# A change to a kernel

A Trainium2 kernel in Tile. Each change is traced through the code before it is run; then its result is given, and at the end why.

## The inputs

From the reference program:

~~~python
D_MODEL = 1024
BATCH = 1
SEQ = 512
DEPTH = 2
N_META = 16
D_ATTN = 512
D_REC = 512
D_MIX = D_ATTN + D_REC
ATTN_HEADS = 4
ATTN_HEAD_DIM = 64
V_HEAD_DIM = 2 * ATTN_HEAD_DIM
ROPE_DIM = ATTN_HEAD_DIM // 4
ROPE_THETA = 500000.0
REC_BLOCKS = 8
REC_BLOCK_DIM = D_REC // REC_BLOCKS
CONV_WIDTH = 4
LRU_C = 8.0
D_FF = -(-8 * D_MODEL // (3 * 256)) * 256
Q_BLOCK = 128
EPS = 1e-6
N_IN = 3 * D_ATTN + 2 * D_REC
CHUNK = 64
QBLOCK = 128
MIX_WIDTH = D_MODEL
HEAD_DIM = 64
CONV_WIDTH_2 = MIX_WIDTH // 4
CONV_K = 3
ATT_WIDTH = (MIX_WIDTH - CONV_WIDTH_2) // 2
DSA_HEADS = ATT_WIDTH // HEAD_DIM
CHK_HEADS = ATT_WIDTH // HEAD_DIM
ROPE_DIM_2 = HEAD_DIM // 4
IDX_HEADS = 8
IDX_DIM = 32
IDX_ROPE_DIM = IDX_DIM // 4
TOPK_MAX = 256
BAND_CHUNKS = 8
REL_CLIP = 128
REL_SIZE = (CHUNK - 1) + REL_CLIP + 1
MEM_LEN = 256
MEM_HEADS = 4
MEM_HEAD_DIM = D_MODEL // MEM_HEADS
D_FF_2 = 4 * D_MODEL
LN_EPS = 1e-5
ALPHA = (2.0 * DEPTH) ** 0.25
BETA = (8.0 * DEPTH) ** -0.25
def setup_inputs(seed=0):
    out = dict(first_inputs(seed))
    for name, value in second_inputs(seed + 1).items():
        if name != "x":
            out[name + "_2"] = value
    return out
def setup_inputs(seed=0):
    import zlib
    import numpy as np
    out = dict(_drawn_inputs(seed))
    spreads = {}
    factors = {'q_norm_g': 3.429, 'k_norm_g': 3.094, 'lambda_q2': 2.729, 'b_rg': 8.0, 'b_ig': 8.0}
    for name, (base, spread) in spreads.items():
        noise = np.random.default_rng([zlib.crc32(name.encode()), seed]).standard_normal(out[name].shape)
        drawn = base * np.exp(spread * noise) if base else spread * noise
        out[name] = __import__('jax').numpy.asarray(drawn.astype(out[name].dtype))
    for name, factor in factors.items():
        out[name] = (out[name] * factor).astype(out[name].dtype)
    return out
~~~

## The kernel

This version passes the check below. Parts that the changes do not touch are left out, as marked.

~~~python
import itertools
import math
from contextlib import ExitStack
import concourse.bass as bass
import concourse.tile as tile
from concourse import mybir
from concourse._compat import with_exitstack
F32 = mybir.dt.float32
F32R = mybir.dt.float32r
BF = mybir.dt.bfloat16
I32 = mybir.dt.int32
AF = mybir.ActivationFunctionType
OP = mybir.AluOpType
AX = mybir.AxisListType
D = 1024
S = 512
NM = 16
T = S + NM
FF1 = 2816
FF2 = 4096
SWAP = [i + 8 if i < 8 else i - 8 if i < 16 else i for i in range(32)]
G_MIX, G_FFN, QG, KG, SUB, CW, CB, BRG, BIG, LRU, RECG, LAM = 0, 8, 16, 17, 18, 19, 35, 39, 43, 47, 51, 55
N_PAR1 = 59
C_ID, C_BLK, C_MASK = 0, 128, 130
C_COS = C_MASK + 240
C_SIN = C_COS + T
C_INV = C_SIN + T
N_CST = C_INV + 4
LN_G, LN_B, CW2 = 0, 24, 48
N_PAR2 = 54
ALPHA = 4.0 ** 0.25
TWO_PI = (6.28125, float.fromhex("0x1.fb4p-10"), 2 * math.pi - 6.28125 - float.fromhex("0x1.fb4p-10"))
SWAP4 = [i + 4 if i < 4 else i - 4 if i < 8 else i for i in range(32)]
RSQRT = (0.7235756368277992, -0.8286977591370136, 0.7162484347877347, -0.6910104446405826)
LOW = -1e30
TAKEN = -3e38
@with_exitstack
def both_blocks(ctx: ExitStack, tc: tile.TileContext, xT, cst, par1, w1in, w1out, w1gu, w1dn, wgate,
                memT, pos, par2, rel, w2in, w2mix, w2mq, w2mkv, w2mo, w2f1, w2f2, out):
    nc = tc.nc
    consts = ctx.enter_context(tc.tile_pool(name="consts", bufs=1))
    wpool = ctx.enter_context(tc.tile_pool(name="w", bufs=1))
    res = ctx.enter_context(tc.tile_pool(name="res", bufs=1))
    psum = ctx.enter_context(tc.tile_pool(name="psum", bufs=1, space=bass.MemoryType.PSUM))
    BANKS = {"mm": 3, "sc": 2, "tr": 1, "av": 1, "bc": 1}
    EXTRA = {"mix1": None, "ff1": None, "mix2": "tr", "cross": "tr", "ff2": None}
    extra, turns = None, {}
    ALL = [(0, 264), (264, 528)]
    REAL = [(16, 528)]
    h = []
    for k in range(8):
        h.append(res.tile([128, T], F32, name=f"h{k}"))
    cs = consts.tile([128, C_COS], F32)
    ct = consts.tile([128, N_CST - C_COS], F32)
    xa = [(res.tile([128, T], F32R, name=f"xh{k}"), res.tile([128, T], F32R, name=f"xl{k}")) for k in range(8)]
    ident = cs[:, C_ID:C_ID + 128]
    blk = cs[:, C_BLK:C_BLK + 2]
    ones = consts.tile([128, 128], F32)
    nc.vector.memset(ones, 1.0 / D)
    one2 = consts.tile([128, 2], F32)
    nc.vector.memset(one2, 1.0)
    ident_b = consts.tile([128, 128], BF)
    mask_b = consts.tile([128, 240], BF)
    cos1, sin1 = ct[:, :T], ct[:, T:2 * T]
    inv = ct[:, 2 * T:]
    def f(ap):
        return ap.bitcast(F32)
    def weight(src, kt=8):
        raw = wpool.tile([128, 8, 128], F32, name="wraw", bufs=3)
        nc.sync.dma_start(raw[:, :kt], src)
        hi = wpool.tile([128, 8, 128], F32R, name="whi", bufs=3)
        nc.scalar.copy(hi[:, :kt], raw[:, :kt])
        lo = wpool.tile([128, 8, 128], F32R, name="wlo", bufs=3)
        nc.vector.tensor_sub(lo[:, :kt], raw[:, :kt], f(hi[:, :kt]))
        return hi, lo
    def mm3(ps, wh, wl, xh, xl, first, last):
        nc.tensor.matmul(ps, wh, xh, start=first, stop=False)
        nc.tensor.matmul(ps, wh, xl, start=False, stop=False)
        nc.tensor.matmul(ps, wl, xh, start=False, stop=last)
    def bank(name):
        n = turns[name] = turns.get(name, 0) + 1
        if name == extra and n % (BANKS[name] + 1) == 0:
            name = "bc"
        return psum.tile([128, 512], F32, name=name, bufs=BANKS[name])
    def share(part):
        nonlocal extra
        extra = EXTRA[part]
    def proj(w, xs, spans):
        got = []
        for a, b in spans:
            ps = bank("mm")
            for k, (xh, xl) in enumerate(xs):
                mm3(ps[:, :b - a], w[0][:, k], w[1][:, k], xh[:, a:b], xl[:, a:b], k == 0, k == len(xs) - 1)
            got.append((ps[:, :b - a], a, b))
        return got
    def split(hi, lo, x):
        nc.scalar.copy(hi, x)
        nc.vector.tensor_sub(lo, x, f(hi))
    def pieces(p, hi, lo, scale):
        nc.scalar.activation(hi, p, AF.Copy, scale=scale)
        nc.vector.scalar_tensor_tensor(lo, p, scale, f(hi), op0=OP.mult, op1=OP.subtract)
    def rsqrt(pool, v, rows, n):
        y = pool.tile([128, 16], F32, name="nwy", bufs=3)
        t = pool.tile([128, 16], F32, name="nwt", bufs=3)
        v, y, t = v[:rows, :n], y[:rows, :n], t[:rows, :n]
        nc.vector.tensor_scalar(y.bitcast(I32), v.bitcast(I32), -0.5, 1597463007.0, op0=OP.mult, op1=OP.add)
        u = pool.tile([128, 16], F32, name="nwu", bufs=3)[:rows, :n]
# ... lines 108 to 115 left out
    def rnorm(pool, xs, a, b, rhs, n, eps):
        c = rhs.shape[1]
        ch = 88 if (b - a) % 88 == 0 else 128
        J = (b - a) // ch
        ps = bank("av")
        for j in range(J):
            for e, x in enumerate(xs):
                nc.tensor.matmul(ps[:ch, 2 * j:2 * j + 2], x[:, a + ch * j:a + ch * j + ch], rhs[:, :2], start=e == 0,
                                 stop=e == len(xs) - 1)
        v = pool.tile([128, 16], F32, name="nwv", bufs=3)
        nc.vector.tensor_scalar(v[:ch, :2 * J], ps[:ch, :2 * J], 1.0 / n, eps, op0=OP.mult, op1=OP.add)
        y = rsqrt(pool, v, ch, 2 * J)
        got = []
        per = J if J * ch <= 512 else J // 2
        if rhs is blk:
            rep = pool.tile([128, 12, 64], F32, name="nrep", bufs=1)
            nc.scalar.copy(rep[:ch, :2 * J], y[:, :, None].to_broadcast([ch, 2 * J, 64]))
        for j0 in range(0, J, per):
            ps = bank("bc")
            for j in range(j0, j0 + per):
                src = rep[:ch, 2 * j:2 * j + 2].rearrange("p a b -> p (a b)") if rhs is blk else \
                    y[:, 2 * j:2 * j + 1].to_broadcast([ch, 128])
                nc.tensor.transpose(ps[:, ch * (j - j0):ch * (j - j0 + 1)], src, ident[:ch, :ch])
            got.append((ps[:, :ch * per], a + ch * j0, a + ch * (j0 + per)))
        return got
    def sumsq(pool, tiles, a, b):
        acc = pool.tile([128, T], F32, name="ss_acc", bufs=1)
        sq = pool.tile([128, T], F32, name="ss_sq", bufs=1)
        for i, t in enumerate(tiles):
            o = sq if i else acc
            nc.gpsimd.tensor_mul(o[:, a:b], t[:, a:b], t[:, a:b])
            if i:
                nc.gpsimd.tensor_add(acc[:, a:b], acc[:, a:b], sq[:, a:b])
        return [acc]
    WOUT = ((0, 1, 2, 3, 4, 5, 6, 7),)
    PAIRS, HEAD = 4, (4, 2, 3)
    TOPK = (1, 2, 3)
    STEPS2 = ('H', 'I', 'i1', 'i2', 'i3', 'Q1', 'Q0', 'Q2', 'C0', 'd0', 'A00', 'C1', 'A01', 'p', 'A10', 'A11', 'C2', 'v0', 'd2', 'v1', 'p', 'p', 'd3', 'A20', 'd1', 'A21')
    STEPS1 = ("q01", "a0", "q2", "a1", "g01", "q3", "a2", "g2", "a3", "g3")
    QROWS = [(0, 16)] + [(16 + 128 * i, 144 + 128 * i) for i in range(4)]
    KEYS = [128, 256, 384, 512, 528]
    for l in range(2):
        share("mix1")
        lam_init = 0.8 - 0.6 * math.exp(-0.3 * l)
        late = REAL if l == 1 else ALL
        l0 = late[0][0]
        with ExitStack() as lay:
            small = lay.enter_context(tc.tile_pool(name="small", bufs=1))
            par = small.tile([128, N_PAR1], F32)
            nc.sync.dma_start(par, par1[l])
            def col(c):
                return par[:, c:c + 1]
            def prep(gain, a, b):
                for k in range(8):
                    hi, lo = xa[k]
                    nc.scalar.activation(hi[:, a:b], h[k][:, a:b], AF.Copy, scale=col(gain + k))
                    nc.vector.scalar_tensor_tensor(lo[:, a:b], h[k][:, a:b], col(gain + k), f(hi[:, a:b]),
                                                   op0=OP.mult, op1=OP.subtract)
            w0 = None
            if l == 0:
                w0 = weight(w1in[l, 12])
                for k in range(8):
                    nc.sync.dma_start(h[k], xT[k])
# ... lines 179 to 182 left out
            if l == 0:
                with tc.tile_pool(name="first", bufs=1) as fp:
                    acc = fp.tile([128, T], F32)
                    for k in range(8):
                        sq = fp.tile([128, T], F32, name="sq", bufs=3)
                        nc.scalar.activation(sq if k else acc, h[k], AF.Square)
                        if k:
                            nc.vector.tensor_add(acc, acc, sq)
                    rows = rnorm(small, [acc], 0, T, one2, D, 1e-6)
            else:
                rows = rnorm(small, sumsq(small, h, 0, T), 0, T, one2, D, 1e-6)
            rbc = small.tile([128, T], F32, name="rbc", bufs=1)
            for p, a, b in rows:
                nc.scalar.copy(rbc[:, a:b], p)
            lt = small.tile([128, 8], F32)
# ... lines 198 to 200 left out
            nc.tensor.matmul(ps[:, :2], ones, lt[:, 0:2], start=True, stop=True)
            nc.scalar.activation(lt[:, 2:4], ps[:, :2], AF.Exp, scale=float(D))
            nc.vector.tensor_sub(lt[:, 4:5], lt[:, 3:4], lt[:, 2:3])
            nc.vector.tensor_scalar(lt[:, 5:6], lt[:, 4:5], -lam_init, None, op0=OP.add)
            neglam = lt[:, 5:6]
            gs = small.tile([128, 10], F32)
# ... lines 207 to 209 left out
            lc = small.tile([128, 9, 4], F32)
            L = par[:, LRU:LRU + 4]
            nc.scalar.activation(lc[:, 0], L, AF.Abs)
            nc.scalar.activation(lc[:, 1], lc[:, 0], AF.Exp, scale=-1.0)
            nc.vector.tensor_scalar(lc[:, 2], lc[:, 1], 2.0, None, op0=OP.add)
            nc.vector.reciprocal(lc[:, 2], lc[:, 2])
# ... lines 216 to 226 left out
            with ExitStack() as mixer:
                actb = mixer.enter_context(tc.tile_pool(name="actb", bufs=1))
                at = mixer.enter_context(tc.tile_pool(name="at", bufs=1))
                with ExitStack() as recs:
                    rec = recs.enter_context(tc.tile_pool(name="rec", bufs=1, side="right"))
                    wg = wpool.tile([128, 8, 128], F32, name="wraw", bufs=3)
                    nc.sync.dma_start(wg, wgate[l])
                    wgh = rec.tile([128, 8, 128], F32R)
                    wgl = rec.tile([128, 8, 128], F32R)
# ... lines 236 to 239 left out
                    for i in range(4):
                        w = weight(w1in[l, 12 + i]) if i or w0 is None else w0
                        xr = rec.tile([128, T + 3], F32, name="xr", bufs=1)
                        nc.gpsimd.memset(xr[:, 0:3], 0.0)
                        for p, a, b in proj(w, xa, ALL):
                            nc.vector.tensor_mul(xr[:, 3 + a:3 + b], p, rbc[:, a:b])
                        xc = rec.tile([128, T], F32, name="xc", bufs=1)
                        nc.scalar.activation(xc, xr[:, 3:], AF.Identity, bias=col(CB + i), scale=col(CW + 12 + i))
                        for j in range(3):
                            nc.vector.scalar_tensor_tensor(xc, xr[:, j:j + T], col(CW + 4 * j + i), xc,
                                                           op0=OP.mult, op1=OP.add)
                        xch = rec.tile([128, T], F32R, name="xch", bufs=1)
                        xcl = rec.tile([128, T], F32R, name="xcl", bufs=1)
                        split(xch, xcl, xc)
                        rg = rec.tile([128, T], F32, name="rg", bufs=1)
                        ig = rec.tile([128, T], F32, name="ig", bufs=1)
                        for gi, g in enumerate((rg, ig)):
                            for a, b in ALL:
                                ps = bank("sc")
                                mm3(ps[:, :b - a], wgh[:, 4 * gi + i], wgl[:, 4 * gi + i], xch[:, a:b], xcl[:, a:b],
                                    True, True)
                                nc.scalar.activation(g[:, a:b], ps[:, :b - a], AF.Tanh, scale=0.5,
                                                     bias=gs[:, 2 + 4 * gi + i:3 + 4 * gi + i])
                        nc.vector.scalar_tensor_tensor(ig, ig, 1.0, xc, op0=OP.add, op1=OP.mult)
                        d = rec.tile([128, T], F32, name="d", bufs=1)
                        nc.scalar.activation(d, rg, AF.Tanh, scale=lc[:, 7, i:i + 1], bias=lc[:, 7, i:i + 1])
                        nc.scalar.activation(rg, rg, AF.Exp, scale=lc[:, 8, i:i + 1], bias=lc[:, 8, i:i + 1])
                        nc.vector.scalar_tensor_tensor(rg, rg, 1.0, d, op0=OP.add, op1=OP.mult)
                        nc.vector.scalar_tensor_tensor(d, rg, 2.0, rg, op0=OP.add, op1=OP.mult)
# ... lines 269 to 273 left out
                        hh = at.tile([128, T], F32, name=f"hh{i}", bufs=1)
# ... lines 275 to 277 left out
                odd = odds.enter_context(tc.tile_pool(name="odd", bufs=1, side="right"))
                heads, mix = {}, [None] * 8
                def qkv(hd):
                    pool = at if hd % 2 == 0 else odd
                    qs = pool.tile([128, 2, T], F32R, name="qs", bufs=1)
                    k1 = pool.tile([128, 2, T], F32R, name="k1", bufs=1)
                    k2 = pool.tile([128, 2, T], F32R, name="k2", bufs=1)
                    for m, gain, spans in ((4 + hd, col(KG), ALL), (hd, gs[:, 0:1], late)):
                        w = weight(w1in[l, m])
                        raw = at.tile([128, T], F32, name="raw", bufs=3)
                        sq = at.tile([128, T], F32, name="sq", bufs=1)
# ... lines 289 to 298 left out
                        hi = at.tile([128, T], F32R, name="nh", bufs=1)
                        lo = at.tile([128, T], F32R, name="nl", bufs=1)
                        split(hi[:, a0:b0], lo[:, a0:b0], raw[:, a0:b0])
                        for e in range(2):
                            r = slice(64 * e, 64 * e + 64)
                            if m < 4:
                                dst = ((qs, 0, hi), (qs, 64, lo))
                            else:
                                dst = ((k1, 0, hi), (k1, 64, hi), (k2, 0, lo), (k2, 64, lo))
                            for t, o, src in dst:
                                nc.sync.dma_start(f(t[o:o + 64, e, a0:b0]), f(src[r, a0:b0]))
                    w = weight(w1in[l, 8 + hd])
                    raw = at.tile([128, T], F32, name="raw", bufs=3)
                    for p, a, b in proj(w, xa, ALL):
                        nc.vector.tensor_mul(raw[:, a:b], p, rbc[:, a:b])
                    vh = pool.tile([128, 5, 128], F32R, name="vh", bufs=1)
                    vl = pool.tile([128, 5, 128], F32R, name="vl", bufs=1)
# ... lines 316 to 326 left out
                def attend1(hd):
                    qs, k1, k2, vh, vl = heads[hd]
                    oT = at.tile([128, T], F32, name="oT", bufs=1)
                    sq = at.tile([128, T], F32, name="osq", bufs=1)
                    for grp in range(2):
                        tiles = ((0, 1, 2) if l == 0 else (1, 2)) if grp == 0 else (3, 4)
                        g0, g1 = QROWS[tiles[0]][0], QROWS[tiles[-1]][1]
                        kts = tiles[-1] + 1
                        ath = at.tile([128, 5, 272], F32R, name="ath", bufs=1)
                        atl = at.tile([128, 5, 272], F32R, name="atl", bufs=1)
# ... lines 337 to 339 left out
                        for i in tiles:
                            q0, q1 = QROWS[i]
                            n = q1 - q0
                            nk = KEYS[i]
                            cut = [(0, max(nk, 256))] if nk <= 512 else [(0, 272), (272, nk)]
                            pr = []
                            st = at.tile([128, 12], F32, name="st", bufs=3)
                            for c in range(2):
                                p = at.tile([128, T], F32, name="p", bufs=3)
                                o = 6 * c
                                pss = []
                                for e, (a, b) in enumerate(cut):
# ... lines 352 to 357 left out
                                    nc.tensor.matmul(ps[:n, :b - a], qs[:, c, q0:q1], k2[:, c, a:b], start=False, stop=True)
                                    nc.vector.tensor_reduce(st[:n, o + e:o + e + 1], ps[:n, :min(b, q1) - a], axis=AX.X,
                                                            op=OP.max, negate=True)
                                    pss.append((ps, a, min(b, nk)))
                                mx = st[:n, o:o + 1]
                                if len(pss) == 2:
                                    mx = st[:n, o + 2:o + 3]
                                    nc.vector.tensor_tensor(mx, st[:n, o:o + 1], st[:n, o + 1:o + 2], OP.min)
                                for e, (ps, a, b) in enumerate(pss):
                                    nc.scalar.activation(p[:n, a:b], ps[:n, :b - a], AF.Exp, bias=mx,
                                                         accum_out=st[:n, o + 3 + e:o + 4 + e])
                                if len(pss) == 2:
                                    nc.vector.tensor_add(st[:n, o + 3:o + 4], st[:n, o + 3:o + 4], st[:n, o + 4:o + 5])
                                nc.vector.reciprocal(st[:n, o + 5:o + 6], st[:n, o + 3:o + 4])
                                pr.append(p)
                            nc.vector.tensor_scalar(st[:n, 11:12], st[:n, 11:12], neglam[:n], None, op0=OP.mult)
                            nc.scalar.activation(pr[1][:n, :nk], pr[1][:n, :nk], AF.Copy, scale=st[:n, 11:12])
                            nc.vector.scalar_tensor_tensor(pr[0][:n, :nk], pr[0][:n, :nk], st[:n, 5:6], pr[1][:n, :nk],
                                                           op0=OP.mult, op1=OP.add)
                            z = q0 - g0
                            full = nk // 128
                            ps = bank("tr")
                            for j in range(full):
                                nc.tensor.transpose(ps[:, 128 * j:128 * j + n], pr[0][:n, 128 * j:128 * j + 128], ident[:n, :n])
                            p3 = ps.rearrange("p (j c) -> p j c", j=4)[:, :full, :n]
                            split(ath[:, :full, z:z + n], atl[:, :full, z:z + n], p3)
                            if nk > 512:
                                ps = bank("tr")
                                nc.tensor.transpose(ps[:16, :n], pr[0][:n, 512:528], ident)
# ... lines 387 to 389 left out
                        for j in range(kts):
                            e = g - 256 if j else 0
                            mm3(ps[:, e:g], vh[:, j], vl[:, j], ath[:, j, e:g], atl[:, j, e:g], j == 0, j == kts - 1)
                        nc.vector.tensor_copy(oT[:, g0:g1], ps[:, :g])
# ... lines 394 to 396 left out
                    hi = actb.tile([128, T], F32R, name=f"bh{hd}")
                    lo = actb.tile([128, T], F32R, name=f"bl{hd}")
                    split(hi[:, l0:], lo[:, l0:], oT[:, l0:])
                    mix[hd] = hi, lo
                def gate(hd):
                    w = weight(w1in[l, 16 + hd])
                    gt = at.tile([128, T], F32, name="raw", bufs=3)
                    for p, a, b in proj(w, xa, late):
                        nc.vector.tensor_mul(gt[:, a:b], p, rbc[:, a:b])
                    nc.scalar.activation(gt[:, l0:], gt[:, l0:], AF.Gelu_apprx_tanh)
                    nc.vector.tensor_mul(hs[hd][:, l0:], hs[hd][:, l0:], gt[:, l0:])
                def recout():
                    rows = rnorm(small, sumsq(small, hs, l0, T), l0, T, one2, 512, 1e-6)
                    t2 = [at.tile([128, 2, T], F32R, name=n, bufs=1) for n in ("qs", "k1", "k2")]
                    t1 = [at.tile([128, 5, 128], F32R, name=n, bufs=1).rearrange("p a b -> p (a b)") for n in ("vh", "vl")]
                    spare = [t[:, e] for t in t2 for e in range(2)] + t1
                    for i in range(4):
                        for p, a, b in rows:
                            nc.vector.scalar_tensor_tensor(hs[i][:, a:b], hs[i][:, a:b], col(RECG + i), p, op0=OP.mult, op1=OP.mult)
                        hi, lo = spare[2 * i], spare[2 * i + 1]
                        split(hi[:, l0:T], lo[:, l0:T], hs[i][:, l0:])
                        mix[4 + i] = hi, lo
                def w_out(ks):
                    for m in range(8):
                        w = weight(w1out[l, m])
                        for a, b in late:
                            ps = bank("mm")
                            for k in ks:
                                mm3(ps[:, :b - a], w[0][:, k], w[1][:, k], mix[k][0][:, a:b], mix[k][1][:, a:b], k == ks[0],
                                    k == ks[-1])
                            nc.vector.tensor_add(h[m][:, a:b], h[m][:, a:b], ps[:, :b - a])
                for step in STEPS1:
                    for c in step[1:]:
                        {"q": qkv, "a": attend1, "g": gate}[step[0]](int(c))
                recout()
                for ks in WOUT:
                    w_out(ks)
                odds.close()
            with ExitStack() as ffn:
                share("ff1")
                ff = ffn.enter_context(tc.tile_pool(name="ff", bufs=1))
                prep(G_FFN, l0, T)
                r2 = small.tile([128, T], F32, name="rbc", bufs=1)
# ... lines 440 to 442 left out
                for nf in (8, 7, 7):
                    ys = []
                    for i in range(nf):
                        wg_ = weight(w1gu[l, 2 * (f0 + i)])
                        sg = ff.tile([128, T], F32, name="sg", bufs=3)
# ... lines 448 to 451 left out
                        su = ff.tile([128, T], F32, name="su", bufs=3)
# ... lines 453 to 455 left out
                        hi = ff.tile([128, T], F32R, name=f"yh{i}")
                        lo = ff.tile([128, T], F32R, name=f"yl{i}")
# ... lines 458 to 464 left out
    FULL = [(0, S)]
    HALF = [(0, 256), (256, 512)]
    QT = [(128 * i, 128 * i + 128) for i in range(4)]
    x2 = [(hi[:, :S], lo[:, :S]) for hi, lo in xa]
    def X(k, a, b):
        return h[k][:, NM + a:NM + b]
    def products(ms, spans, w, xs, evac, after=None):
        ws = {}
        for sp in spans:
            for m in ms:
                if m not in ws:
                    ws[m] = weight(w(m))
                for p, a, b in proj(ws[m], xs, [sp]):
                    evac(m, p, a, b)
            if after:
                after(*sp)
    def phase(nm, w, xs, evac, head=0, tail=0, after=None):
        products(range(head), HALF, w, xs, evac)
        for m in range(head, nm - tail):
            products([m], FULL, w, xs, evac)
        products(range(nm - tail, nm), HALF, w, xs, evac, after)
    with ExitStack() as blk2:
        sm = blk2.enter_context(tc.tile_pool(name="sm", bufs=1))
        tabs = []
        with tc.tile_pool(name="tab", bufs=1) as tb:
            halfpi = tb.tile([128, 1], F32)
            nc.vector.memset(halfpi, math.pi / 2)
            pi = tb.tile([128, S], I32)
            nc.sync.dma_start(pi, bass.AP(tensor=pos.tensor, offset=pos.offset, ap=[[0, 128], [1, S]]))
            pf = tb.tile([128, S], F32)
            nc.vector.tensor_copy(pf, pi)
            for n in range(2):
                ang = tb.tile([128, S], F32, name="ang")
                tn = tb.tile([128, S], F32, name="tn")
                if n:
                    co = sm.tile([128, S], F32, name="co")
                    si = sm.tile([128, S], F32, name="si")
                else:
                    co, si = cos1[:, :S], sin1[:, :S]
                nc.vector.tensor_scalar(ang, pf, inv[:, 2 * n:2 * n + 1], None, op0=OP.mult)
# ... lines 505 to 511 left out
                nc.scalar.activation(ang, ang, AF.Abs)
                nc.scalar.activation(co, ang, AF.Sin, bias=halfpi, scale=-1.0)
                tabs.append((co, si))
        def parts(pool, name, shape=None, **kw):
            return (pool.tile(shape or [128, S], F32R, name=name + "h", **kw),
                    pool.tile(shape or [128, S], F32R, name=name + "l", **kw))
        def rope(p, a, b, tab, swap):
            co, si = tab
            t = sm.tile([128, S], F32, name="rt", bufs=1)
            u = sm.tile([128, S], F32, name="ru", bufs=1)
            nc.vector.stream_shuffle(t[:, a:b], p, swap)
            nc.vector.tensor_mul(u[:, a:b], p, co[:, a:b])
            nc.gpsimd.tensor_mul(t[:, a:b], t[:, a:b], si[:, a:b])
            nc.vector.tensor_add(u[:, a:b], u[:, a:b], t[:, a:b])
            return u[:, a:b]
        class Norm:
            def __init__(self, pool, g, b, xs, store=False):
                self.pool, self.g, self.b, self.xs, self.store = pool, g, b, xs, store
                self.acc = pool.tile([128, S], F32, name="acc")
            def add(self, m, p, a, b, first=True, last=True):
                if first:
                    nc.vector.scalar_tensor_tensor(X(m, a, b), X(m, a, b), ALPHA, p, op0=OP.mult, op1=OP.add)
                else:
                    nc.vector.tensor_add(X(m, a, b), X(m, a, b), p)
                if last:
                    if m == 0:
                        nc.gpsimd.tensor_copy(self.acc[:, a:b], X(m, a, b))
                    else:
                        nc.gpsimd.tensor_add(self.acc[:, a:b], self.acc[:, a:b], X(m, a, b))
            def finish(self, a, b):
# ... lines 542 to 545 left out
                for k in range(8):
                    nc.vector.tensor_sub(X(k, a, b), X(k, a, b), mu)
                    sq = self.pool.tile([128, 256], F32, name=f"nsq{k}")
                    nc.scalar.activation(sq, X(k, a, b), AF.Square)
                    if k % 2 and k < 2 * PAIRS:
                        nc.gpsimd.tensor_add(sq, sq, pairs.pop())
                    pairs.append(sq)
# ... lines 553 to 568 left out
        for l in range(2):
            par = sm.tile([128, N_PAR2], F32, name="par2", bufs=2)
# ... lines 571 to 573 left out
            mixp = keep.enter_context(tc.tile_pool(name="mixp", bufs=1, side="right"))
            mixb = parts(mixp, "mb", [128, 6, S])
            mix = [None, None] + [(mixb[0][:, k], mixb[1][:, k]) for k in range(6)]
            with ExitStack() as mixer:
                mx = mixer.enter_context(tc.tile_pool(name="mx", bufs=1))
                dq = mx.tile([128, 6, S], F32R, name="dq")
                dk = parts(mx, "dk")
                dvv = parts(mx, "dvv", [128, 4, 128])
                iw = mx.tile([128, 4, 8], F32, name="iw")
                sc = [mx.tile([128, QT[i][1]], F32, name=f"isc{i}") for i in range(4)]
                nc.gpsimd.memset(sc[0][:, :128], 0.0)
                nc.gpsimd.memset(sc[0][:64, 64:128], LOW)
                idxs = ExitStack()
                idx = idxs.enter_context(tc.tile_pool(name="idx", bufs=1, side="right"))
                iq = idx.tile([128, 8, S], F32R, name="iq")
                ik = idx.tile([128, S], F32R, name="ik")
                nat, chk, ch = {}, {}, None
                def win(m):
                    return w2in[l, m]
                def natural():
                    return parts(mx, "n", bufs=1)
                def transposed(raw, n):
                    ps = bank("tr")
                    for j in range(4):
                        nc.tensor.transpose(ps[:, 128 * j:128 * j + n], raw[:n, QT[j][0]:QT[j][1]], ident[:n, :n])
                    return ps.rearrange("p (j c) -> p j c", j=4)
                def attend(ps, nk, bias, dst):
                    st = mx.tile([128, 4], F32, name="st", bufs=4)
                    p = mx.tile([128, S + 2], F32, name="p", bufs=2)
                    nc.vector.tensor_tensor_reduce(p[:, :nk], ps[:, :nk], bias, scale=-1.0, scalar=3.4e38, op0=OP.add,
                                                   op1=OP.min, accum_out=st[:, 0:1])
                    nc.scalar.activation(p[:, :nk], p[:, :nk], AF.Exp, bias=st[:, 0:1], scale=-1.0, accum_out=st[:, 1:2])
                    nc.vector.reciprocal(st[:, 2:3], st[:, 1:2])
                    nc.scalar.activation(p[:, :nk], p[:, :nk], AF.Copy, scale=st[:, 2:3])
                    turn(p, nk, dst)
                def turn(p, nk, dst):
                    ps = bank("tr")
                    for j in range(nk // 128):
                        nc.tensor.transpose(ps[:, 128 * j:128 * j + 128], p[:, 128 * j:128 * j + 128], ident)
                    split(dst[0], dst[1], ps[:, :nk].rearrange("p (j c) -> p j c", c=128))
                def scores(q, k1, k2, n):
                    ps = bank("sc")
                    n = max(n, 256)
                    nc.tensor.matmul(ps[:, :n], q, k1[:, :n], start=True, stop=False)
                    nc.tensor.matmul(ps[:, :n], q, k2[:, :n], start=False, stop=True)
                    return ps
                def index_in(m, p, a, b):
                    hi, lo = natural()
                    split(hi, lo, rope(p, a, b, tabs[1], SWAP4))
                    for e in range(4):
                        for o, t in ((0, hi), (32, lo), (64, hi), (96, lo)):
                            nc.sync.dma_start(f(iq[o:o + 32, 4 * m + e]), f(t[32 * e:32 * e + 32]))
                def head_in(m, p, a, b):
                    if m == 2:
                        u = rope(p, a, b, tabs[1], SWAP4)
                        if a == 0:
                            nat[0] = natural()
                        hi = nat[0][0][:, a:b]
                        nc.scalar.copy(hi, u)
                        nc.scalar.copy(ik[:64, a:b], u[:64])
                        nc.vector.tensor_sub(ik[64:, a:b], u[64:], f(hi[64:]))
                    elif m == 4:
                        split(dk[0][:, a:b], dk[1][:, a:b], rope(p, a, b, tabs[0], SWAP))
                    else:
                        if a == 0:
                            nat[1] = mx.tile([128, S], F32, name="bt", bufs=1)
# ... lines 640 to 646 left out
                def H():
                    products(HEAD, HALF, win, x2, head_in)
                def I():
                    products((0, 1), FULL, win, x2, index_in)
                def indexer(i):
                    q0, q1 = QT[i]
                    for hd in range(8):
                        ps = bank("sc")
                        nc.tensor.matmul(ps[:, :q1], iq[:, hd, q0:q1], ik[:, :q1], start=True, stop=True)
                        rl = mx.tile([128, S + 2], F32, name="p", bufs=2)
                        nc.scalar.activation(rl[:, :q1], ps[:, :q1], AF.Relu)
                        if hd:
                            nc.vector.scalar_tensor_tensor(sc[i][:, :q1], rl[:, :q1], iw[:, i, hd:hd + 1], sc[i][:, :q1],
                                                           op0=OP.mult, op1=OP.add)
                        else:
                            nc.vector.tensor_scalar(sc[i][:, :q1], rl[:, :q1], iw[:, i, 0:1], None, op0=OP.mult)
                    nc.gpsimd.memset(sc[i][:64, q1 - 64:q1], LOW)
                def topk(i):
                    n = QT[i][1]
                    for r in range(16):
                        m8 = mx.tile([128, 8], F32, name="m8", bufs=4)
                        nc.vector.max(m8, sc[i][:, :n])
                        nc.vector.match_replace(sc[i][:, :n], m8, sc[i][:, :n], TAKEN)
                        if r % 4 == 3:
                            yield
                    nc.vector.tensor_scalar(sc[i][:, :n], sc[i][:, :n], TAKEN / 2, LOW, op0=OP.is_gt, op1=OP.mult)
                    ready.add(i)
                    yield
                ready = {0}
                bg = itertools.chain(*(topk(i) for i in TOPK))
                def stack(dst, hi, lo):
                    for e in range(2):
                        nc.sync.dma_start(f(dst[e][:64]), f(hi[64 * e:64 * e + 64]))
                        nc.sync.dma_start(f(dst[e][64:]), f(lo[64 * e:64 * e + 64]))
                def Q(k):
                    w = weight(win(5 + k))
                    for p, a, b in proj(w, x2, FULL):
                        hi, lo = natural()
                        pieces(rope(p, a, b, tabs[0], SWAP), hi, lo, 0.125)
                        stack([dq[:, 2 * k], dq[:, 2 * k + 1]], hi, lo)
                def dsa(i):
                    while i not in ready:
                        next(bg)
                    q0, q1 = QT[i]
                    for par_ in range(2):
                        r = slice(64 * par_, 64 * par_ + 64)
                        aT = parts(mx, "da", [128, 4, 3, 128])
                        for n in range(3):
                            ps = scores(dq[:, 2 * n + par_, q0:q1], dk[0], dk[1], q1)
                            attend(ps, q1, sc[i][:, :q1], (aT[0][:, :i + 1, n], aT[1][:, :i + 1, n]))
                        ps = bank("av")
                        for j in range(i + 1):
                            mm3(ps[:, :384], dvv[0][:, j], dvv[1][:, j], aT[0][:, j], aT[1][:, j], j == 0, j == i)
                        p3 = ps[r, :384].rearrange("p (n c) -> p n c", n=3)
                        split(mixb[0][r, 0:3, q0:q1], mixb[1][r, 0:3, q0:q1], p3)
                def open_ch():
                    idxs.close()
                    return keep.enter_context(tc.tile_pool(name="ch", bufs=1, side="right"))
                def C(pr):
                    ks = [[ch.tile([128, S], F32R, name=n, bufs=3) for n in ("ck1", "ck2", "cq")] for e in range(2)]
                    w = weight(win(8 + 3 * pr))
                    for p, a, b in proj(w, x2, FULL):
                        hi, lo = natural()
                        split(hi, lo, p)
                        stack([ks[0][0], ks[1][0]], hi, hi)
                        stack([ks[0][1], ks[1][1]], lo, lo)
                    w = weight(win(9 + 3 * pr))
                    for p, a, b in proj(w, x2, FULL):
                        hi, lo = natural()
                        pieces(p, hi, lo, 0.125)
                        stack([ks[0][2], ks[1][2]], hi, lo)
                    w = weight(win(10 + 3 * pr))
                    raw = sm.tile([128, S], F32, name="rt", bufs=1)
                    for p, a, b in proj(w, x2, FULL):
                        nc.scalar.copy(raw, p)
                    cv = parts(mx, "cv", [128, 4, 128], bufs=2)
                    split(cv[0], cv[1], transposed(raw, 128))
                    chk[pr] = ks, cv
                def A(pr, e):
                    ks, cv = chk[pr]
                    k1, k2, q = ks[e]
                    r = slice(64 * e, 64 * e + 64)
                    bt = mx.tile([128, S], F32, name="bt", bufs=1)
                    nc.sync.dma_start(bt, rel[l, 2 * pr + e])
                    nc.gpsimd.memset(bt[:64, S - 64:], LOW)
                    for g in range(2):
                        aT = parts(mx, "ca", [128, 4, 256], bufs=1)
                        kts = 2 * g + 2
                        for t in aT:
                            nc.gpsimd.memset(f(t[:, kts - 1, 0:128]), 0.0)
                        for z in range(2):
                            i = 2 * g + z
                            q0, q1 = QT[i]
                            ps = scores(q[:, q0:q1], k1, k2, q1)
                            attend(ps, q1, bt[:, S - q1:], [t[:, :i + 1, 128 * z:128 * z + 128] for t in aT])
                            next(bg, None)
                        ps = bank("av")
                        for j in range(kts):
                            mm3(ps[:, :256], cv[0][:, j], cv[1][:, j], aT[0][:, j], aT[1][:, j], j == 0, j == kts - 1)
                        o = slice(256 * g, 256 * g + 256)
                        split(mixb[0][r, 3 + pr, o], mixb[1][r, 3 + pr, o], ps[r, :256])
                def conv(n):
                    u = mx.tile([128, S + 2], F32, name="p", bufs=2)
                    y = sm.tile([128, S], F32, name="rt", bufs=1)
                    nc.gpsimd.memset(u[:, :2], 0.0)
                    w = weight(win(17 + 3 * n))
                    for p, a, b in proj(w, x2, FULL):
                        nc.scalar.copy(u[:, 2:], p)
                    w = weight(win(18 + 3 * n))
                    for p, a, b in proj(w, x2, FULL):
                        nc.vector.tensor_mul(u[:, 2:], u[:, 2:], p)
                    nc.vector.tensor_scalar(y, u[:, 0:S], par[:, CW2 + n:CW2 + n + 1], None, op0=OP.mult)
                    for j in (1, 2):
                        nc.vector.scalar_tensor_tensor(y, u[:, j:j + S], par[:, CW2 + 2 * j + n:CW2 + 2 * j + n + 1], y,
                                                       op0=OP.mult, op1=OP.add)
                    w = weight(win(19 + 3 * n))
                    for p, a, b in proj(w, x2, FULL):
                        nc.vector.tensor_mul(y, y, p)
                    mix[n] = [ch.tile([128, S], F32R, name=t, bufs=3) for t in (("ck1", "ck2") if n else ("cq", "ck2"))]
                    split(mix[n][0], mix[n][1], y)
                run = {"H": H, "I": I, "i": indexer, "Q": Q, "d": dsa, "C": C, "A": A, "v": conv,
                       "p": lambda: next(bg, None)}
                for step in STEPS2:
                    if step[0] in "CAv" and ch is None:
                        ch = open_ch()
                    run[step[0]](*(int(c) for c in step[1:]))
            share("cross")
            cross = ExitStack()
            kvp = cross.enter_context(tc.tile_pool(name="kvp", bufs=1))
            mems = ExitStack()
            mp = mems.enter_context(tc.tile_pool(name="mp", bufs=1))
            ln = Norm(mp, LN_G, LN_B, x2)
            phase(8, lambda m: w2mix[l, m], mix, ln.add, tail=2, after=ln.finish)
            mem = [parts(mp, f"mem{k}", [128, 256]) for k in range(8)]
            for k in range(8):
                mr = kvp.tile([128, 256], F32, name="mr", bufs=2)
                nc.sync.dma_start(mr, memT[k])
                split(mem[k][0], mem[k][1], mr)
            mk = [parts(kvp, f"mk{k}", [128, 256]) for k in range(8)]
            mv = parts(kvp, "mv", [128, 2, D])
            for m in range(8):
                w = weight(w2mkv[l, m])
                for p, a, b in proj(w, mem, [(0, 256)]):
                    split(mk[m][0], mk[m][1], p)
            for c in range(4):
                pss = [bank("mm")[:, :256] for _ in range(2)]
                for e in range(2):
                    w = [t.rearrange("p a b -> p (a b)").rearrange("p (a b) -> p a b", b=256) for t in weight(w2mkv[l, 8 + 2 * c + e])]
                    for j, ps in enumerate(pss):
                        for k in range(4):
                            hi, lo = mem[4 * e + k]
                            mm3(ps, hi[:, QT[j][0]:QT[j][1]], lo[:, QT[j][0]:QT[j][1]], w[0][:, k], w[1][:, k],
                                e + k == 0, e + k == 4)
# ... lines 800 to 804 left out
            with cross:
                cr = cross.enter_context(tc.tile_pool(name="cr", bufs=1))
                mop = cross.enter_context(tc.tile_pool(name="mop", bufs=1, side="right"))
                mo = [parts(mop, f"mo{k}") for k in range(8)]
                def heads(m, p, a, b):
                    if m % 2 == 0 and a == 0:
                        qs[m] = parts(cr, "mq0", bufs=2)
                        qs[m + 1] = parts(cr, "mq1", bufs=2)
                    pieces(p, qs[m][0][:, a:b], qs[m][1][:, a:b], 1.0 / 16)
                    if m % 2 and b == S:
                        head_(m // 2)
                def head_(hd):
                    aT = parts(cr, "ma", [128, 2, S])
                    for i in range(4):
                        q0, q1 = QT[i]
# ... lines 820 to 823 left out
                        st = cr.tile([128, 4], F32, name="st", bufs=4)
                        p = cr.tile([128, 256], F32, name="p", bufs=3)
                        nc.vector.tensor_reduce(st[:, 0:1], ps[:, :256], axis=AX.X, op=OP.max, negate=True)
                        nc.scalar.activation(p, ps[:, :256], AF.Exp, bias=st[:, 0:1], accum_out=st[:, 1:2])
                        nc.vector.reciprocal(st[:, 2:3], st[:, 1:2])
                        nc.vector.tensor_scalar(p, p, st[:, 2:3], None, op0=OP.mult)
                        turn(p, 256, [t[:, :, q0:q1] for t in aT])
                    for e in range(2):
                        ps = bank("av")
                        o = slice(256 * hd + 128 * e, 256 * hd + 128 * e + 128)
                        for j in range(2):
                            mm3(ps, mv[0][:, j, o], mv[1][:, j, o], aT[0][:, j], aT[1][:, j], j == 0, j == 1)
                        split(mo[2 * hd + e][0], mo[2 * hd + e][1], ps)
                qs = {}
# ... lines 838 to 840 left out
            with ExitStack() as ffn:
                share("ff2")
                ff = ffn.enter_context(tc.tile_pool(name="ff", bufs=1))
                ln = Norm(ff, LN_G + 16, LN_B + 16, x2 if l == 0 else None, l == 1)
                for part in range(4):
                    ys = [parts(ff, f"y{i}") for i in range(8)]
                    def up(m, p, a, b):
                        r = ff.tile([128, S], F32, name="r", bufs=3)
                        nc.scalar.activation(r[:, a:b], p, AF.Relu)
                        nc.gpsimd.tensor_mul(r[:, a:b], r[:, a:b], r[:, a:b])
                        split(ys[m][0][:, a:b], ys[m][1][:, a:b], r[:, a:b])
                    phase(8, lambda m: w2f1[l, 8 * part + m], x2, up, head=0 if part else 3)
                    phase(8, lambda m: w2f2[l, m, :, 8 * part:8 * part + 8], ys,
                          lambda m, p, a, b: ln.add(m, p, a, b, part == 0, part == 3),
                          tail=3 if part == 3 else 0, after=ln.finish if part == 3 else None)
def _tiles(w):
    import numpy as np
    L, K, N = w.shape
    return np.ascontiguousarray(w.reshape(L, K // 128, 128, N // 128, 128).transpose(0, 3, 2, 1, 4))
def _values(w):
    import numpy as np
    L, K, N = w.shape
    return np.ascontiguousarray(w.reshape(L, 2, 4, 128, N // 256, 256).transpose(0, 4, 1, 3, 2, 5)).reshape(L, N // 128, 128, 8, 128)
def _cols(v, n):
    L = v.shape[0]
    return v.reshape(L, n, 128).transpose(0, 2, 1)
def _second_in(w):
    import numpy as np
    offs = np.cumsum((0, 256, 256, 256, 384, 64, 64, 256, 32, 8, 384, 384, 384))
    cb, cc, ch, dq, dk, dv, iq, ik, iw, cq, ck, cv = (w[:, :, a:b] for a, b in zip(offs[:-1], offs[1:]))
    got = [iq, ik, ik, ik, ik, dv, iw, np.zeros((2, D, 56), w.dtype), dk, dk, dq]
    for p in range(3):
        got += [t[:, :, 128 * p:128 * p + 128] for t in (ck, cq, cv)]
    for p in range(2):
        got += [t[:, :, 128 * p:128 * p + 128] for t in (cc, ch, cb)]
    return np.concatenate(got, 2)
def kernel(**inputs):
# ... lines 878 to 939 left out
    for name, a in arrays.items():
        args.append(nc.dram_tensor(name, a.shape, mybir.dt.from_np(a.dtype), kind="ExternalInput").ap())
    args.append(nc.dram_tensor("out_0_dram", (8, 128, S), F32, kind="ExternalOutput").ap())
# ... lines 943 to 948 left out
~~~

## The check

Each version is built for the chip and then run in the instruction-level simulator with its race detector on. The run must end, and the outputs must be finite and agree with the reference within bounds. A version can fail by a data race, a semaphore race, a deadlock, NaN or inf, wrong values, a read of memory that it has not written, or a refusal by the build. The simulator fills memory that was never written with NaN and refuses most reads of bytes that still belong to an earlier tile. Tile gives a tile its slot at its first write; tiles of one tag take their slots in the order in which the code first writes them, while other ready work may be reordered; a deadlock over slots is found when the kernel is built.

## Change 1, to the kernel above

~~~diff
--- before.py
+++ after.py
@@ -148,6 +148,7 @@
                 nc.gpsimd.tensor_add(acc[:, a:b], acc[:, a:b], sq[:, a:b])
         return [acc]
     WOUT = ((0, 1, 2, 3, 4, 5, 6, 7),)
+    BYDVE = ("d3", "A20", "d1", "A21")
     PAIRS, HEAD = 4, (4, 2, 3)
     TOPK = (1, 2, 3)
     STEPS2 = ('H', 'I', 'i1', 'i2', 'i3', 'Q1', 'Q0', 'Q2', 'C0', 'd0', 'A00', 'C1', 'A01', 'p', 'A10', 'A11', 'C2', 'v0', 'd2', 'v1', 'p', 'p', 'd3', 'A20', 'd1', 'A21')
@@ -604,7 +605,10 @@
                                                    op1=OP.min, accum_out=st[:, 0:1])
                     nc.scalar.activation(p[:, :nk], p[:, :nk], AF.Exp, bias=st[:, 0:1], scale=-1.0, accum_out=st[:, 1:2])
                     nc.vector.reciprocal(st[:, 2:3], st[:, 1:2])
-                    nc.scalar.activation(p[:, :nk], p[:, :nk], AF.Copy, scale=st[:, 2:3])
+                    if now in BYDVE:
+                        nc.vector.tensor_scalar(p[:, :nk], p[:, :nk], st[:, 2:3], None, op0=OP.mult)
+                    else:
+                        nc.scalar.activation(p[:, :nk], p[:, :nk], AF.Copy, scale=st[:, 2:3])
                     turn(p, nk, dst)
                 def turn(p, nk, dst):
                     ps = bank("tr")
@@ -690,7 +694,7 @@
                     q0, q1 = QT[i]
                     for par_ in range(2):
                         r = slice(64 * par_, 64 * par_ + 64)
-                        aT = parts(mx, "da", [128, 4, 3, 128])
+                        aT = [t.rearrange("p (j n c) -> p j n c", j=4, n=3) for t in parts(mx, "aT", [128, 1536], bufs=2)]
                         for n in range(3):
                             ps = scores(dq[:, 2 * n + par_, q0:q1], dk[0], dk[1], q1)
                             attend(ps, q1, sc[i][:, :q1], (aT[0][:, :i + 1, n], aT[1][:, :i + 1, n]))
@@ -719,7 +723,7 @@
                     raw = sm.tile([128, S], F32, name="rt", bufs=1)
                     for p, a, b in proj(w, x2, FULL):
                         nc.scalar.copy(raw, p)
-                    cv = parts(mx, "cv", [128, 4, 128], bufs=2)
+                    cv = parts(mx, "cv", [128, 4, 128], bufs=1)
                     split(cv[0], cv[1], transposed(raw, 128))
                     chk[pr] = ks, cv
                 def A(pr, e):
@@ -730,7 +734,7 @@
                     nc.sync.dma_start(bt, rel[l, 2 * pr + e])
                     nc.gpsimd.memset(bt[:64, S - 64:], LOW)
                     for g in range(2):
-                        aT = parts(mx, "ca", [128, 4, 256], bufs=1)
+                        aT = [t[:, :1024].rearrange("p (j c) -> p j c", j=4) for t in parts(mx, "aT", [128, 1536], bufs=2)]
                         kts = 2 * g + 2
                         for t in aT:
                             nc.gpsimd.memset(f(t[:, kts - 1, 0:128]), 0.0)
@@ -766,10 +770,10 @@
                     split(mix[n][0], mix[n][1], y)
                 run = {"H": H, "I": I, "i": indexer, "Q": Q, "d": dsa, "C": C, "A": A, "v": conv,
                        "p": lambda: next(bg, None)}
-                for step in STEPS2:
-                    if step[0] in "CAv" and ch is None:
+                for now in STEPS2:
+                    if now[0] in "CAv" and ch is None:
                         ch = open_ch()
-                    run[step[0]](*(int(c) for c in step[1:]))
+                    run[now[0]](*(int(c) for c in now[1:]))
             share("cross")
             cross = ExitStack()
             kvp = cross.enter_context(tc.tile_pool(name="kvp", bufs=1))
~~~

### Trace

1. The hunks, in order.
- `BYDVE`: a new tuple of four step names, no memory.
- `attend`: in steps `d3`, `A20`, `d1`, `A21` the scaling of `p[:, :nk]` by `st[:, 2:3]` moves from ScalarE to VectorE; it reads the new name `now`.
- `dsa`: `aT` moves from tags `dah`/`dal` `[128, 4, 3, 128]` to tags `aTh`/`aTl` `[128, 1536]`, `bufs=2`, viewed as `j n c`.
- `C`: tags `cvh`/`cvl` go from `bufs=2` to `bufs=1`.
- `A`: `aT` moves from tags `cah`/`cal` `[128, 4, 256]` to the same `aTh`/`aTl`, first 1024 columns, viewed as `j c`.
- Step loop: `step` is renamed `now`.

2. Is `now` bound when `attend` reads it? `attend` is a closure in `both_blocks`, and `for now in STEPS2` assigns `now` in that function before each `run[now[0]]` call. The first `attend` comes in `d0`, with `now == 'd0'`. All four names in `BYDVE` occur in `STEPS2`. The `STEPS1` loop has its own `step`.

3. The new VectorE instruction. `p` is an fp32 SBUF tile and `st[:, 2:3]` a `[128, 1]` fp32 SBUF pointer scalar; both start at partition 0, so no inputs lie in different quadrants. Output and input are the same range `p[:, :nk]`, a full in-place overlap without a shift. Its neighbour on VectorE is `nc.vector.reciprocal(st[:, 2:3], st[:, 1:2])`, which writes the scalar just before. The Trainium skill, page "VectorE: DVE Perf Modes", warns that such a same-engine scalar read is stale without a semaphore. Both instructions are traced outside any critical section and name tile `st`, so Tile records the read-after-write and emits the wait. The ScalarE `Exp` write of `p` and the TensorE read in `turn` are tracked the same way. The product is the same fp32 multiply.

4. Views of `aT` in `dsa`. 4·3·128 = 1536, matching the tile. For `d0`, `aT[0][:, :1, n]` is `[128, 1, 128]` at columns 128n; the matmul reads `aT[0][:, 0]`, columns 0..383, all written for n = 0, 1, 2. For `d3`, j runs 0..3, columns 0..1535, and `split` writes `[:, :4, n]` for each n. The moving size stays 384, within one bank. Every read byte is written in the same tile first.

5. Views of `aT` in `A`. For g = 0, `kts = 2`: the memset covers j = 1, columns 0:128; z = 0 writes j = 0, 0:128; z = 1 writes j = 0..1, 128:256. The matmuls read j = 0, 1, columns 0:256, fully covered. For g = 1, `kts = 4`: memset j = 3, 0:128; z = 0 writes j = 0..2, 0:128; z = 1 writes j = 0..3, 128:256. Covered again, so nothing left over by a `dsa` tile is read. Columns 1024..1535 are never touched.

6. Slots of `aTh`/`aTl`. Each tile is created, written and read inside one trip of `par_` or `g`, and its last reader, the `mm3` into `bank("av")`, stands before the next tile's first write. First writes follow code order: d0 (two tiles), A00 (two), A01 (two), and so on to A21. Tile n+2 needs the release of tile n, whose readers all precede it in the code. No cycle arises from this tag.

7. Space in `mx`, per partition. Before: `da` 2·6144 = 12288, `ca` 2·4096 = 8192, `cv` 2·2·2048 = 8192, total 28672. After: `aT` 2·2·6144 = 24576, `cv` 2·2048 = 4096, total 28672. The footprint is equal to the byte.

8. Slots of `cvh`/`cvl` with one buffer. Writer: `split(cv[0], cv[1], transposed(raw, 128))` at the end of `C(pr)`. Readers: `mm3(ps[:, :256], cv[0][:, j], cv[1][:, j], ...)` in `A(pr, 0)` and `A(pr, 1)`, through `chk[pr]`. The order in `STEPS2` is `C0, d0, A00, C1, A01, p, A10, A11, C2`. So the tile of `C1` is first written before `A01`, which still reads the tile of `C0`. With two buffers both were live; now the `C1` write has to wait for the release of the `C0` tile, after the last `mm3` of `A01` with g = 1. `C2` follows `A11`, so that pair is harmless.

9. Can the scheduler run `A01` ahead of the blocked `split` of `C1`? That depends on what `A01` needs. The blocked `split` reads `transposed(raw, 128)`, a PSUM tile from `bank("tr")`, which stays live until the `split` runs. `BANKS` gives `tr` one buffer. With `extra == "tr"` (`EXTRA["mix2"]`; the `share` call lies in lines left out), every second request, `n % 2 == 0`, goes to `bc`, also one buffer; without it every request stays on `tr`. `A01` calls `attend` four times (g = 0, 1; z = 0, 1), and each calls `turn`, which takes `bank("tr")`. Let the `C1` transpose be request n. Requests n+1..n+4 belong to `A01`; n+2 and n+4 have the parity of n and so the same tag, whether `tr` or `bc`. Without the alternation, n+1 already collides.

10. Can the order within that tag be swapped? Tiles of one tag are first written in code order, so the `C1` transpose takes the single bank before request n+2. Its own inputs are available: `raw` comes from the `proj` in `C1`, and the `ck1`/`ck2`/`cq` tags hold three buffers, as before. If it were delayed, request n+2 would still queue behind it.

11. The chain, written out. The `split` in `C1` waits for the `cvh` slot. That slot is released after `A01`'s `mm3` for g = 0 and g = 1. The g = 0 `mm3` reads `aT` columns 128:256, written by the `split` in `turn` for z = 1, which is request n+2. The transposes of request n+2 wait for the one bank of their tag. That bank is held by the `C1` transposed tile, released only after the `split` in `C1`. The chain closes on itself, independent of timing, in layer l = 0.

12. Weighing. Steps 2 to 7 close: the name is bound, the new operand is legal and ordered, the views are covered, and space is unchanged. Parts of `head_in` are left out, but the change does not touch them and the cycle rests on printed lines only. The slot cycle of steps 8 to 11 holds on every schedule and is met while the kernel is built, before any instruction is simulated. The forecast is a deadlock between the single `cv` slot and the single transpose bank.

Verdict before the run: it deadlocks (chance of passing: 4 in 100).

### Result

The version deadlocked.

~~~text
DeadlockException: Deadlock detected!
Tile aTl_14071 (needed by I-14073, InstMemset from kernel.py::740) is waiting for a slot of tag 'aTl' (without tag= or offset=, a tile's tag is its name) of pool 'mx' (bufs=2); all of that tag's slots are held by aTl_13929, aTl_13982.
Tile aTh_14070 (needed by I-14072, InstMemset from kernel.py::740) is waiting for a slot of tag 'aTh' (without tag= or offset=, a tile's tag is its name) of pool 'mx' (bufs=2); all of that tag's slots are held by aTh_13928, aTh_13981.
Tile cvh_13916 (needed by I-13923, InstTensorCopy from kernel.py::97) is waiting for a slot of tag 'cvh' (without tag= or offset=, a tile's tag is its name) of pool 'mx' (bufs=1); all of that tag's slots are held by cvh_13551.
Tile tr_13955 (needed by I-13956, InstMatmult from kernel.py::616) is waiting for a slot of tag 'tr' (without tag= or offset=, a tile's tag is its name) of pool 'psum' (bufs=1); all of that tag's slots are held by tr_13918.
Tile sc_14127 (needed by I-14128, InstMatmult from kernel.py::621) is waiting for a slot of tag 'sc' (without tag= or offset=, a tile's tag is its name) of pool 'psum' (bufs=2); all of that tag's slots are held by sc_14074, sc_14088.
Tile bt_14197 (needed by I-14198, InstDMACopy from kernel.py::734) is waiting for a slot of tag 'bt' (without tag= or offset=, a tile's tag is its name) of pool 'mx' (bufs=1); all of that tag's slots are held by bt_14067.
Tile p_14078 (needed by I-14079, InstCustomDveAnt from kernel.py::604) is waiting for a slot of tag 'p' (without tag= or offset=, a tile's tag is its name) of pool 'mx' (bufs=2); all of that tag's slots are held by p_13950, p_14016.
Tile ck1_14306 (needed by I-14346, InstDMACopy from kernel.py::683) is waiting for a slot of tag 'ck1' (without tag= or offset=, a tile's tag is its name) of pool 'ch' (bufs=3); all of that tag's slots are held by ck1_13795, ck1_13798, ck1_14303.
[cut]
~~~

## Trying a fix

Steps 8 to 11 found it: `cvh_13916` is the write of `C1`, `cvh_13551` the tile of `C0`, `tr_13918` the held transpose; the `aTl`, `aTh` waits follow. The message is cut. Moving `C1` behind `A01` ends the overlap and keeps `bufs=1`; `C2` already follows `A11`.

~~~diff
--- before.py
+++ after.py
@@ -152,5 +152,5 @@
     PAIRS, HEAD = 4, (4, 2, 3)
     TOPK = (1, 2, 3)
-    STEPS2 = ('H', 'I', 'i1', 'i2', 'i3', 'Q1', 'Q0', 'Q2', 'C0', 'd0', 'A00', 'C1', 'A01', 'p', 'A10', 'A11', 'C2', 'v0', 'd2', 'v1', 'p', 'p', 'd3', 'A20', 'd1', 'A21')
+    STEPS2 = ('H', 'I', 'i1', 'i2', 'i3', 'Q1', 'Q0', 'Q2', 'C0', 'd0', 'A00', 'A01', 'C1', 'p', 'A10', 'A11', 'C2', 'v0', 'd2', 'v1', 'p', 'p', 'd3', 'A20', 'd1', 'A21')
     STEPS1 = ("q01", "a0", "q2", "a1", "g01", "q3", "a2", "g2", "a3", "g3")
     QROWS = [(0, 16)] + [(16 + 128 * i, 144 + 128 * i) for i in range(4)]
~~~

Every reader of a `cv` tile now precedes the next tile's first write, so the wait looks only backward. `C1` makes no `next(bg)` call, so the `topk` sequence stays; its one `tr` request merely follows the four of `A01`. Space is unchanged. The remaining forward wait, the `ck2` tile of `v1` on `A20`, existed before, and `d3` and `A20` need nothing that `v1` holds. A hidden second slot cycle is the small remaining risk. Chance of passing: 91 in 100.

The patched version passed the check.

The run confirms that the slot cycle is gone and that the reordered `STEPS2` hides no second fault from this check; the patched version was not run on a chip. The patch cures the fault and keeps every hunk of the change. It gives up the place of `C1` ahead of `A01` in the code: the `cv` write of `C1` now waits for `A01`.

## Why change 1 failed

The deciding rule is that a slot frees only after its tile's last reader, while tiles of one tag are first written in code order. Both halves come from how Tile places tiles, the second as the check states it; no skill page is involved. Before the change `cv` had two slots and never more than two live tiles, so the `C1` split could run before `A01` and release the transpose bank.

On a chip. The build stops while the instructions are being ordered, so no program exists and nothing reaches a chip.

The trace in hindsight. Steps 8 to 11 decided it. The sums of step 7 recount to 28672 bytes before and after.

Step 9 rested on a left-out `share` call but covered both cases. The message settles that the contested tag is `tr`, and the ids make request n+2 the likely blocked one, as step 11 said.

The `aTh`/`aTl` waits do not contradict step 6: their holders are likely the two tiles of the stalled `A01`. The patched version keeps `BYDVE`, the shared `aT` tags and the single `cv` slot, and it passed; so none of these fails the check once `C1` follows `A01`.

To carry over. When a tag's `bufs` is lowered, walk the step order and check whether a new tile is first written before the last reader of the tile whose slot it has to take. If so, check whether that reader needs, directly or through other waits, anything that the blocked write produces or holds, such as the only slot of a PSUM tag.
